# A change to a kernel

A Trainium2 kernel in Tile. Each change is traced through the code before it is run; then its result is given, and at the end why.

## The inputs

From the reference program:

~~~python
D_MODEL = 1024
BATCH = 1
SEQ = 512
DEPTH = 1
PLE_DIM = 256
GDN_HEADS = 4
GDN_DK = 128
GDN_DV = 128
CONV_WIDTH = 4
CHUNK = 64
DIFF_HEADS = 4
DIFF_D = 64
DIFF_DV = 2 * DIFF_D
Q_BLOCK = 128
ROPE_THETA = 500000.0
ROPE_DIM = DIFF_D // 4
N_EXPERTS = 32
TOP_K = 4
D_FF = D_MODEL
SWIGLU_LIMIT = 7.0
SWIGLU_ALPHA = 1.702
MOE_BLOCK = 128
DN_ALPHA = (2 * DEPTH) ** 0.25
DN_BETA = (8 * DEPTH) ** -0.25
LN_EPS = 1e-5
RMS_EPS = 1e-6
GDN_QK_W = GDN_HEADS * GDN_DK
GDN_V_W = GDN_HEADS * GDN_DV
DIFF_QK_W = DIFF_HEADS * 2 * DIFF_D
DIFF_V_W = DIFF_HEADS * DIFF_DV
MIX_W = GDN_V_W + DIFF_V_W
IN_SIZES = (GDN_QK_W, GDN_QK_W, GDN_V_W, GDN_V_W, GDN_HEADS, GDN_HEADS, DIFF_QK_W, DIFF_QK_W, DIFF_V_W)
IN_OFFSETS = tuple(int(o) for o in np.cumsum(IN_SIZES)[:-1])
IN_W = int(sum(IN_SIZES))
CONV_CH = 2 * GDN_QK_W + GDN_V_W
kernel_name = 'hybrid_gdn_diffattn_moe_deepnorm'
F32 = jnp.float32
_first_inputs = setup_inputs
_narrow_inputs = setup_inputs
~~~

The reference program's inputs, by name, type and shape:

~~~text
x: float32 [1, 512, 1024]
p: float32 [1, 1, 512, 256]
positions: int32 [1, 512]
w_in: float32 [1, 1024, 3592]
conv_w: float32 [1, 4, 1536]
a_log: float32 [1, 4]
dt_bias: float32 [1, 4]
gdn_norm_w: float32 [1, 128]
lam_q1: float32 [1, 64]
lam_k1: float32 [1, 64]
lam_q2: float32 [1, 64]
lam_k2: float32 [1, 64]
diff_norm_w: float32 [1, 128]
w_out: float32 [1, 1024, 1024]
ln1_g: float32 [1, 1024]
ln1_b: float32 [1, 1024]
router_w: float32 [1, 1024, 32]
router_b: float32 [1, 32]
w_gu: float32 [1, 32, 1024, 2048]
b_gu: float32 [1, 32, 2048]
w_down: float32 [1, 32, 1024, 1024]
b_down: float32 [1, 32, 1024]
ln2_g: float32 [1, 1024]
ln2_b: float32 [1, 1024]
ple_w: float32 [1, 256, 1024]
ple_gate_w: float32 [1, 1024, 1024]
ple_gate_b: float32 [1, 1024]
ln3_g: float32 [1, 1024]
ln3_b: float32 [1, 1024]
~~~

## The kernel

This version passes the check below. Parts that the changes do not touch are left out, as marked.

~~~python
import math
from contextlib import ExitStack
import numpy as np
import concourse.bass as bass
import concourse.tile as tile
from concourse import mybir
from concourse._compat import with_exitstack
F32 = mybir.dt.float32
F32R = mybir.dt.float32r
BF = mybir.dt.bfloat16
I32 = mybir.dt.int32
U32 = mybir.dt.uint32
AF = mybir.ActivationFunctionType
OP = mybir.AluOpType
# ... lines 15 to 17 left out
S = 512
D = 1024
NT = 4
NE = 32
# ... lines 22 to 24 left out
DN_ALPHA = 2.0 ** 0.25
# ... lines 26 to 30 left out
def build(ctx, tc, x, p, positions, w_in, conv_w, a_log, dt_bias, gdn_norm_w,
# ... lines 32 to 35 left out
    V, A, T, G, SY = nc.vector, nc.scalar, nc.tensor, nc.gpsimd, nc.sync
    cst = ctx.enter_context(tc.tile_pool(name="cst", bufs=1))
    s8 = ctx.enter_context(tc.tile_pool(name="s8", bufs=20))
    drp = ctx.enter_context(tc.tile_pool(name="drp", bufs=1, space=DRAM))
# ... lines 40 to 42 left out
    def slot(shape, dt=F32, name="b"):
# ... lines 44 to 48 left out
    def small(shape, name, bufs=1, dt=F32):
        return sm.tile(shape, dt, name=name, tag=name, bufs=bufs)
    def half(shape, name, dt=F32):
        return sm.tile(shape, dt, name=name, tag="h2", bufs=9)
    def const(shape, name, dt=F32):
        return cst.tile(shape, dt, name=name)
# ... lines 55 to 57 left out
        if dbg is not None and name in dbg:
            SY.dma_start(out=dbg[name], in_=ap)
    def rows(t, n, offset=0, parts=128):
# ... lines 61 to 100 left out
    G.iota(colf, pattern=[[1, 128]], base=0, channel_multiplier=0, allow_small_or_imprecise_dtypes=True)
    G.iota(pcol, pattern=[[0, 1]], base=0, channel_multiplier=1, allow_small_or_imprecise_dtypes=True)
    V.tensor_scalar(ident, colf, pcol, None, op0=OP.is_equal)
# ... lines 104 to 110 left out
        SY.dma_start(out=xt[t], in_=x[0, t * 128:(t + 1) * 128, :])
# ... lines 112 to 141 left out
    SY.dma_start(out=pvr[0:48, :], in_=conv_w[0].rearrange("t (b c) -> (t b) c", c=128))
    SY.dma_start(out=pvr[48:49, :], in_=gdn_norm_w)
    SY.dma_start(out=pvr[49:50, :], in_=diff_norm_w)
    SY.dma_start(out=wba, in_=wv[:, :, 2048:2056])
    SY.dma_start(out=posi, in_=positions.rearrange("o (t p) -> p (o t)", p=128), allow_slow_non_contiguous=True)
    for i, v in enumerate((lam_q1, lam_k1, lam_q2, lam_k2)):
        SY.dma_start(out=lamv[:, i, :], in_=rows(v, 64))
# ... lines 149 to 161 left out
    def setup():
# ... lines 163 to 165 left out
        G.iota(it(0), pattern=[[1, 2], [0, 64]], **fl)
        G.iota(it(1), pattern=[[1, 4], [0, 32]], **fl)
        G.iota(it(2), pattern=[[1, 8], [0, 16]], **fl)
        G.iota(it(3), pattern=[[0, 2], [1, 2], [0, 32]], **fl)
        G.iota(it(4), pattern=[[0, 4], [1, 2], [0, 16]], **fl)
        ps = bank([128, 512], name="pm")
# ... lines 172 to 178 left out
        V.scalar_tensor_tensor(tri, colf, pcol, blk1, op0=OP.is_ge, op1=OP.mult)
# ... lines 180 to 193 left out
        c1 = 6.28125
# ... lines 195 to 210 left out
        for i in range(2):
            V.scalar_tensor_tensor(lj[:, i], lamv[:, 2 * i], 1.0, lamv[:, 2 * i + 1], op0=OP.mult, op1=OP.mult,
                                   accum_out=ls[:, i:i + 1])
# ... lines 214 to 216 left out
    def evac_conv(nm, h, ps):
# ... lines 218 to 222 left out
        acc = half([128, S], "cacc") if nm == "gv" else st[0][:, h, :]
        A.activation(acc, ps, AF.Copy, scale=w(3))
# ... lines 225 to 238 left out
        ps = bank([128, S], name="pba")
# ... lines 240 to 250 left out
        ps = bank([128, 8, 8], name="pba2")
# ... lines 252 to 315 left out
        V.tensor_tensor(t, y, y, op=OP.mult)
        V.tensor_tensor(t, t, v, op=OP.mult)
        V.tensor_scalar(t, t, -0.5, 1.5, op0=OP.mult, op1=OP.add)
        V.tensor_tensor(y, y, t, op=OP.mult)
    def rsqrt(dst, v, scale, eps, k):
        V.tensor_scalar(v, v, scale, eps, op0=OP.mult, op1=OP.add)
        act(dst, v, AF.Ln)
        act(dst, dst, AF.Exp, scale=-0.5)
# ... lines 324 to 326 left out
    def gdn():
# ... lines 328 to 337 left out
        V.tensor_scalar(beta, beta, 0.5, 0.5, op0=OP.mult, op1=OP.add)
# ... lines 339 to 341 left out
        V.tensor_tensor(t1, t1, ldf, op=OP.min)
# ... lines 343 to 348 left out
        V.tensor_scalar(lam, lam, LAM_INIT, None, op0=OP.add)
        yield
        V.tensor_scalar(t2, t1, 2.0, None, op0=OP.add)
        V.reciprocal(t2, t2)
        V.tensor_tensor(t1, t1, t2, op=OP.mult)
        V.tensor_tensor(t2, t1, t1, op=OP.mult)
# ... lines 355 to 357 left out
        V.scalar_tensor_tensor(t3, t3, 1.0, t1, op0=OP.add, op1=OP.mult)
        V.tensor_scalar(t1, ldf, 0.0, None, op0=OP.max)
        V.scalar_tensor_tensor(ldf, t3, 2.0, t1, op0=OP.mult, op1=OP.add)
        V.scalar_tensor_tensor(ld, ld, -1.0, nea.unsqueeze(2).to_broadcast([128, 2, 8]), op0=OP.mult, op1=OP.mult)
        yield
        ps = bank([128, 2, 16], name="pg")
# ... lines 364 to 376 left out
        for j in range(len(jobs) + 1):
            nxt = None
            if j < len(jobs):
                h, src, dst, sc = jobs[j]
# ... lines 381 to 438 left out
        SY.dma_start(out=Dg, in_=dgd[0].rearrange("r u j c -> (r u) j c"))
# ... lines 440 to 452 left out
        SY.dma_start(out=dgd[1].rearrange("r u m i -> (r u) m i"), in_=DX)
        SY.dma_start(out=dgd[2].rearrange("r u i m -> (r u) i m"), in_=DX2)
        for r in range(8):
            b = slice(16 * r, 16 * r + 16)
            SY.dma_start(out=XT[b, :, b], in_=dgd[1, r].rearrange("u m i -> m u i"))
            SY.dma_start(out=X[b, :, b], in_=dgd[2, r].rearrange("u i m -> i u m"))
        yield
        for lev, msk in ((0, m32), (1, m64)):
            cur = None
            for q in range(5):
                nxt = None
                if q < 4:
                    us = quads[q]
                    nl = half([128, 4, 128], "E")
                    G.tensor_tensor(nl, NA[:, us], msk.unsqueeze(1).to_broadcast([128, 4, 128]), op=OP.mult)
                    ps = four(lambda u: nl[:, u - 4 * q], lambda u: X[:, u], q, "pny")
                    ny = half([128, 4, 128], "EG")
                    A.activation(ny, ps, AF.Copy)
# ... lines 471 to 483 left out
        for q in (0, 2, 1, 3):
# ... lines 485 to 494 left out
            A.activation(Vt, pv_, AF.Copy)
# ... lines 496 to 499 left out
            A.activation(WT[:, us], ps2, AF.Copy)
# ... lines 501 to 503 left out
        for c in range(8):
            vn, pw = {}, {}
            if c:
                for pr in range(2):
                    u = pr * 8 + c
                    pw[pr] = bank([128, 128], name="pws")
                    for hp in range(2):
                        b = slice(hp * 64, hp * 64 + 64)
# ... lines 512 to 515 left out
            for pr in range(2):
                u = pr * 8 + c
                if c:
                    vn[pr] = small([128, 128], "vn", 4)
# ... lines 520 to 522 left out
            if c < 7:
                for pr in range(2):
                    u = pr * 8 + c
                    ps = [bank([128, 128], name="pS") for _ in range(2)]
                    for hp in range(2):
                        b = slice(hp * 64, hp * 64 + 64)
                        T.matmul(ps[hp], KDc[b, u, :], vn[pr][b, :], start=True, stop=True)
                    s2 = small([128, 2, 128], "St", 4)
# ... lines 531 to 543 left out
            for pr in range(2):
# ... lines 545 to 547 left out
                if c:
                    for hp in range(2):
                        b = slice(hp * 64, hp * 64 + 64)
                        T.matmul(po[b, :], Qu[:, u, b], s_[:, hp, :], start=True, stop=False, skip_group_check=True)
                T.matmul(po, QK[:, u], v_, start=c == 0, stop=True, skip_group_check=True)
                A.activation(O[c // 2][:, pr, c % 2, :], po, AF.Copy)
                scr = half([128, 128], "scr")
                A.activation(scr, po, AF.Square, accum_out=ssq[:, (c // 2) * 4 + pr * 2 + c % 2:(c // 2) * 4 + pr * 2 + c % 2 + 1])
# ... lines 556 to 562 left out
    def rope_T(hf, st, dstd, nm):
# ... lines 564 to 568 left out
        for tp in range(2):
# ... lines 570 to 574 left out
            m = small([128, 4, 2, 4, 8], "rm", 1)
# ... lines 576 to 579 left out
            V.tensor_tensor(x1, m[:, 0], m[:, 1], op=OP.subtract)
# ... lines 581 to 587 left out
        for h in range(2):
            A.activation(dstd[0][:, 2 * hf + h, :], pst[h], AF.Copy)
# ... lines 590 to 596 left out
    def att_score(i, h):
# ... lines 598 to 603 left out
        mx = small([128, 2], "mx", 4)
        sums = small([128, 2], "sums", 4)
        pss = []
        for c in range(2):
            b = slice(c * 64, c * 64 + 64)
# ... lines 609 to 617 left out
        for c in range(2):
            act(pr[c][:, :n], pss[c][:, :n], AF.Exp, bias=mx[:, c:c + 1], scale=0.125, accum_out=sums[:, c:c + 1])
        yield
        V.reciprocal(sums, sums)
        V.tensor_scalar(sums[:, 1:2], sums[:, 1:2], lam, -1.0, op0=OP.mult, op1=OP.mult)
        V.tensor_scalar(pr[1][:, :n], pr[1][:, :n], sums[:, 1:2], None, op0=OP.mult)
        V.scalar_tensor_tensor(pr[0][:, :n], pr[0][:, :n], sums[:, 0:1], pr[1][:, :n], op0=OP.mult, op1=OP.add)
# ... lines 625 to 627 left out
    def att_av(i, h):
# ... lines 629 to 632 left out
        ps = bank([128, S], name="paT")
# ... lines 634 to 636 left out
        A.activation(aT[:, :n * 128], ps[:, :n * 128], AF.Copy)
# ... lines 638 to 643 left out
    def finish_heads(i, src, scol, pre):
        rs = small([128, 4], "rs", 2)
        rsqrt(rs, scol, 1.0 / 128.0, 1e-6, 4)
        on = half([128, 4, 128], "on")
        V.tensor_tensor(on, src, rs.unsqueeze(2).to_broadcast([128, 4, 128]), op=OP.mult)
# ... lines 649 to 651 left out
        ps = bank([128, 4, 128], name="poT")
# ... lines 653 to 656 left out
        if pre == "d":
            A.activation(ot[:, 0, 4:8, :], ps, AF.Copy, scale=dnw)
            V.scalar_tensor_tensor(ot[:, 1, 4:8, :], ps, dnw, ot[:, 0, 4:8, :], op0=OP.mult, op1=OP.subtract)
        else:
# ... lines 661 to 666 left out
            A.activation(ot[:, 0, 0:4, :], g, AF.Copy)
            V.tensor_tensor(ot[:, 1, 0:4, :], g, ot[:, 0, 0:4, :], op=OP.subtract)
        done.add((pre + "T", i))
    def gdn_out():
# ... lines 671 to 673 left out
        G.tensor_scalar(ZT[0], ZT[0], gnw, None, op0=OP.mult)
# ... lines 675 to 685 left out
    def att_avs():
        while ("dv", 1) not in done:
            yield
        for i in range(NT):
            sc = small([128, 4], "asq", 2)
            for h in range(4):
# ... lines 692 to 694 left out
                A.activation(scr, PO[i][:, h], AF.Square, accum_out=sc[:, h:h + 1])
# ... lines 696 to 704 left out
    def layer_norm(r, gb, dst, eng, halves=False):
        st = small([128, 2, 6], "bst", 2)
        mv = small([128, 2], "bmv", 2)
        rs = small([128, 1], "brs", 2)
# ... lines 709 to 712 left out
        if not halves:
            V.tensor_scalar(r, r, mv[:, 0:1], rs, op0=OP.subtract, op1=OP.mult)
            V.tensor_tensor(r, r, gb[:, 0], op=OP.mult)
            eng.tensor_tensor(dst, r, gb[:, 1], op=OP.add)
            return
        nb = small([128, 1], "bnb")
        V.tensor_scalar(nb, mv[:, 0:1], rs, -1.0, op0=OP.mult, op1=OP.mult)
        for n in range(2):
            c = slice(n * 512, n * 512 + 512)
            if n == 0:
                V.tensor_scalar(r[:, c], r[:, c], rs, nb, op0=OP.mult, op1=OP.add)
            else:
                A.activation(r[:, c], r[:, c], AF.Identity, scale=rs, bias=nb)
        for n in range(2):
            c = slice(n * 512, n * 512 + 512)
            V.tensor_tensor(r[:, c], r[:, c], gb[:, 0, c], op=OP.mult)
            V.tensor_tensor(dst[:, c], r[:, c], gb[:, 1, c], op=OP.add)
    h1d = drp.tile([S, D], F32, name="h1d")
    acc = drp.tile([S, D], F32, name="acc")
    RW = pconst([128, 8, NE], "RW")
    rb = pconst([128, NE], "rb")
    e32 = pconst([128, NE], "e32")
    OHK = pconst([128, NT, TOPK, NE], "OHK")
    Msk = pconst([128, NT, NE], "Msk", BF)
    GE = const([128, NT, NE], "GE")
# ... lines 738 to 740 left out
    tok = const([128, NT, NE, 5], "tok", BF)
    selb = const([128, 64], "selb", F32R)
    fold = const([128, 64], "fold")
    def raw_src(uid):
        e, n = divmod(uid, 12)
        if e == NE:
            if n == 0:
                return ple_w[0].rearrange("(k p) f -> p k f", p=128)
            kh, ch = divmod(n - 1, 2)
            return ple_gate_w[0].rearrange("(k p) f -> p k f", p=128)[:, 4 * kh:4 * kh + 4, ch * 512:ch * 512 + 512]
        if n < 8:
            ch, kh = divmod(n, 2)
            col = (0, 1024, 512, 1536)[ch]
            return w_gu[0, e].rearrange("(k p) f -> p k f", p=128)[:, 4 * kh:4 * kh + 4, col:col + 512]
        kh, ch = divmod(n - 8, 2)
        return w_down[0, e].rearrange("(k p) f -> p k f", p=128)[:, 4 * kh:4 * kh + 4, ch * 512:ch * 512 + 512]
    NU = NE * 12 + 5
    RAWS, PAIRS = 12, 4
    raw = [None] * RAWS
    def mload(uid, eng=SY):
        if uid < NU:
            i = uid % RAWS
            if raw[i] is None:
                raw[i] = slot([128, 4, 512], name="mr")
            r = raw[i] if uid != NE * 12 else raw[i].rearrange("p (a b) f -> p a (b f)", a=2)
            eng.dma_start(out=r, in_=raw_src(uid))
    slots = const([128, 256], "slots", BF)
    bias = const([128, 2, 512], "bias", F32R)
    dbias = const([128, 512], "dbias", F32R)
    def bias_load():
        braw = slot([128, 3, 512], name="braw")
        for hl in range(2):
            for par in range(2):
                b = slice(hl * 64 + par * 32, hl * 64 + par * 32 + 32)
                SY.dma_start(out=braw[b, 0:2], in_=b_gu[0].rearrange("e (t q f) -> e t q f", t=2, q=2)[:, :, par, :])
                SY.dma_start(out=braw[b, 2], in_=b_down[0, :, par * 512:par * 512 + 512])
        return braw
    def bias_split(braw):
        btmp = slot([128, 3, 512], F32R, name="btmp")
        V.tensor_scalar(braw[:, 1], braw[:, 1], 1.0, None, op0=OP.add)
        A.activation(btmp, braw, AF.Copy)
        for dst, c in ((bias, slice(0, 2)), (dbias, 2)):
            A.activation(dst[0:64], btmp[0:64, c], AF.Copy)
            V.tensor_sub(dst[64:128], braw[64:128, c], btmp[64:128, c])
    def late_loads():
        while ("dk", 1) not in done:
            yield
        SY.dma_start(out=RW, in_=router_w[0].rearrange("(k p) e -> p k e", p=128))
        SY.dma_start(out=rb, in_=rows(router_b, NE))
        G.iota(e32, pattern=[[1, NE]], base=0, channel_multiplier=0, allow_small_or_imprecise_dtypes=True)
        V.tensor_scalar(trs, colf, pcol, None, op0=OP.is_gt)
# ... lines 792 to 794 left out
        V.tensor_copy(tok[:, :, :, 1], pcol.to_broadcast([128, NT * NE]).rearrange("p (a b) -> p a b", a=NT))
        V.tensor_scalar(upper, pcol, 64.0, None, op0=OP.is_ge)
# ... lines 797 to 799 left out
        V.tensor_scalar(selb, colf[:, 0:64], p64[:, 1:2], None, op0=OP.is_equal)
        V.tensor_scalar(fold, colf[:, 0:64], p64[:, 1:2], None, op0=OP.is_equal)
        V.tensor_copy(slots[:, 0:128], colf)
        V.tensor_scalar(slots[:, 128:256], colf, 128.0, None, op0=OP.add)
        while ("dv", 0) not in done:
            yield
        gb = slot([128, 2, D], name="ln1")
        SY.dma_start(out=gb[:, 0], in_=rows(ln1_g, D))
        SY.dma_start(out=gb[:, 1], in_=rows(ln1_b, D))
        lnp[1] = gb
# ... lines 810 to 816 left out
    def mix_out():
# ... lines 818 to 824 left out
        for i in range(NT):
            xr = slot([128, 2, D], name="xr")
            SY.dma_start(out=xr[:, 0], in_=x[0, i * 128:(i + 1) * 128, :])
# ... lines 828 to 833 left out
            for n in range(2):
# ... lines 835 to 843 left out
                V.scalar_tensor_tensor(r[:, n * 512:(n + 1) * 512], xr[:, 0, n * 512:(n + 1) * 512], DN_ALPHA,
                                       ps.rearrange("p a b -> p (a b)"), op0=OP.mult, op1=OP.add)
            layer_norm(r, lnp[1], xr[:, 0], V if i == NT - 1 else G, i == NT - 1)
            A.dma_start(out=h1d[i * 128:(i + 1) * 128, :], in_=xr[:, 0])
            G.dma_start(out=acc[i * 128:(i + 1) * 128, :], in_=xr[:, 0])
            ready.append((i, xr))
            yield
    def routes():
        for i in range(NT):
# ... lines 853 to 858 left out
            for g in range(2):
# ... lines 860 to 862 left out
                A.activation(hT[:, 4 * g:4 * g + 4, :], ps, AF.Copy)
            yield
            ps = bank([128, NE], name="plg")
            for k in range(8):
                T.matmul(ps, hT[:, k, :], RW[:, k, :], start=k == 0, stop=k == 7)
            lg = small([128, NE], "lg", 2)
            v8 = small([128, 8], "v8", 2)
            i8 = small([128, 8], "i8", 2, U32)
            f4 = small([128, 4], "f4", 2)
# ... lines 872 to 875 left out
            V.tensor_tensor(OHK[:, i], e32.unsqueeze(1).to_broadcast([128, TOPK, NE]),
                            f4.unsqueeze(2).to_broadcast([128, TOPK, NE]), op=OP.is_equal)
            with nc.allow_low_precision("sums of four zeros and ones"):
                V.tensor_reduce(Msk[:, i], OHK[:, i].rearrange("p k e -> p e k"), axis=AX.X, op=OP.add)
            nv = small([128, 2], "nv", 2)
            V.tensor_scalar(nv[:, 0:1], v8[:, 0:1], -1.0, None, op0=OP.mult)
            act(lg, lg, AF.Exp, bias=nv[:, 0:1])
            V.scalar_tensor_tensor(GE[:, i], lg, 1.0, Msk[:, i], op0=OP.mult, op1=OP.mult, accum_out=nv[:, 1:2])
            V.reciprocal(nv[:, 1:2], nv[:, 1:2])
            V.tensor_scalar(GE[:, i], GE[:, i], nv[:, 1:2], 1.0 / DN_ALPHA, op0=OP.mult, op1=OP.mult)
# ... lines 886 to 909 left out
    ps = bank([128, NT, NE], name="prk")
    for t in range(NT):
        T.matmul(ps[:, t], trs, Msk[:, t], start=True, stop=t == 0)
        for t2 in range(t):
            T.matmul(ps[:, t], onb, Msk[:, t2], start=False, stop=t2 == t - 1)
    pc = bank([128, NE], name="pcn")
    for t in range(NT):
        T.matmul(pc, onb, Msk[:, t], start=t == 0, stop=t == NT - 1)
    cnt = const([1, NE], "cnt", I32)
    V.tensor_copy(cnt, pc[0:1, :])
    cmax = const([1, 1], "cmax", I32)
    V.tensor_reduce(cmax, pc[0:1, :], axis=AX.X, op=OP.max)
    ft = half([1, 256], "ft")
# ... lines 923 to 929 stand in the diff
    V.tensor_scalar(big[:, 0], pc[0:1, :], 64.5, None, op0=OP.is_lt)
    V.tensor_scalar(big[:, 1], pc[0:1, :], 128.5, None, op0=OP.is_lt)
# ... lines 932 to 938 stand in the diff
    V.tensor_scalar(rkm, rkm, -1.0, None, op0=OP.add)
    V.tensor_scalar(gat[:, 1], pc, 64.5, 64.0, op0=OP.is_lt, op1=OP.mult)
    V.tensor_scalar(gat[:, 0], gat[:, 1], 1.0, None, op0=OP.mult)
    V.tensor_scalar(gat[:, 1], gat[:, 1], upper, None, op0=OP.mult)
    pre.close()
    ctx.enter_context(tc.manual_schedule())
    s2 = ctx.enter_context(tc.tile_pool(name="s2", bufs=1))
    pq = ctx.enter_context(tc.tile_pool(name="pq", bufs=1, space=PSUM))
    def small(shape, name, bufs=1, dt=F32):
        return s2.tile(shape, dt, name=name, tag=name, bufs=bufs)
    rkm2 = small([128, NT, NE], "rkm2")
    V.tensor_tensor(rkm2, rkm, gat[:, 0].unsqueeze(1).to_broadcast([128, NT, NE]), op=OP.add)
    V.tensor_scalar(gat[:, 0], gat[:, 1], 64.0, 4096.0, op0=OP.mult, op1=OP.add)
    V.tensor_scalar(gat[:, 1], gat[:, 1], -64.0, 8192.0, op0=OP.mult, op1=OP.add)
    A.preload_act_table_set("silu_and_others")
    PG, PY, PT, OV = ([pq.tile([128, 512], F32, name=n + str(i)) for i in range(2)] for n in ("pg", "py", "pt", "ov"))
# ... lines 955 to 967 left out
    def mm_bias(ps, e, t, par, start=True):
        T.matmul(ps, lhs_bias(e, par), bias[:, t, :], start=start, stop=False)
    xg = small([128, D], "xg")
    G.memset(xg, 0.0)
    xa = [small([128, 2, 4, 128], "xa%d" % i, dt=F32R) for i in range(3)]
    yt = small([128, D], "yt")
    def turned(e, i):
        return xa[(4 * e + i) % 3]
    ovg = small([128, D], "ovg")
    sb = [small([128, 512], "s"), ovg[:, 0:512]]
    sT = ovg[:, 512:768].rearrange("p (a b) -> p a b", a=4)
    ovT = [small([128, 2, 4, 128], "ovT%d" % i, dt=F32R) for i in range(2)]
    def slot_table(nm):
        t = small([128, 7], nm)
        return t[:, 0:3].bitcast(I32), t[:, 3:5], t[:, 5:7]
    ovi = slot_table("ovi")
    tabs = [slot_table("idx%d" % i) for i in range(3)]
    oh = small([128, NT, 256], "oh", 1, BF)
    def one_hot(e, eng=G):
        for t in range(NT):
            for c, r in ((slice(0, 64), rkm), (slice(64, 256), rkm2)):
                eng.tensor_scalar(oh[:, t, c], slots[:, c], r[:, t, e:e + 1], None, op0=OP.is_equal)
    def table(e, oh, ps, idx, parts=(0, 5)):
        p0, p1 = parts
        ps = ps[:, 0:10].rearrange("p (a b) -> p a b", a=2)
        for j in range(2):
            for t in range(NT):
                T.matmul(ps[:, j, p0:p1], oh[:, t, 128 * j:128 * j + 128], tok[:, t, e, p0:p1], start=t == 0, stop=t == NT - 1)
        if p0 == 0:
            f = idx[2]
            V.tensor_reduce(f, ps[:, :, 0:2], axis=AX.X, op=OP.add)
            for i, c in ((0, 0), (2, 1)):
                V.tensor_scalar(idx[0][:, i:i + 1], f[:, 0:1], gat[:, c, e:e + 1], None, op0=OP.add)
            V.tensor_scalar(idx[0][:, 1:2], f[:, 1:2], 4096.0, None, op0=OP.add)
        if p1 == 5:
            V.tensor_reduce(idx[1], ps[:, :, 2:5], axis=AX.X, op=OP.add)
    def scatter_rows(at, src):
        G.indirect_dma_start(out=acc, out_offset=bass.IndirectOffsetOnAxis(ap=at, axis=0), in_=src, in_offset=None,
                             bounds_check=S - 1, oob_is_err=False, compute_op=OP.add)
    def gather_rows(at, dst):
        G.indirect_dma_start(out=dst, out_offset=None, in_=h1d,
                             in_offset=bass.IndirectOffsetOnAxis(ap=at, axis=0),
                             bounds_check=S - 1, oob_is_err=False)
    def turn4(src, ps):
        ps = ps.rearrange("p (a b) -> p a b", a=4)
        for d in range(4):
            T.transpose(ps[:, d], src[:, d * 128:(d + 1) * 128], ident)
    def parts(ps, dst, scale=None):
        ps = ps.rearrange("p (a b) -> p a b", a=4)
        if scale is None:
            A.activation(dst[:, 0], ps, AF.Copy)
            V.tensor_sub(dst[:, 1], ps, dst[:, 0])
        else:
            A.activation(dst[:, 0], ps, AF.Copy, scale=scale)
            V.scalar_tensor_tensor(dst[:, 1], ps, scale, dst[:, 0], op0=OP.mult, op1=OP.subtract)
    def split_T(src, dst, scale=None, ps=None):
        turn4(src, ps)
        parts(ps, dst, scale)
    C7 = 11.914 / (1.0 + math.exp(-11.914))
    SW = 1.702
    def silu(ps, s):
        A.activation(s, ps, AF.Silu, scale=SW)
    def act_of(s, ps, a):
        V.tensor_scalar(ps, ps, -6.0, 8.0, op0=OP.max, op1=OP.min)
        V.scalar_tensor_tensor(a, s, C7, ps, op0=OP.min, op1=OP.mult)
    ENG = [mybir.EngineType.PE, mybir.EngineType.Activation, mybir.EngineType.DVE, mybir.EngineType.Pool]
    ALL = ENG + [mybir.EngineType.SP]
    def more_x():
        for h in range(2):
            split_T(ovg[:, h * 512:(h + 1) * 512], ovT[h], ps=OV[h])
    def more_mm(e, j, lhs, hl):
        m, i = divmod(j, 2)
        if j < 8:
            if i == 0:
                mm_bias(OV[m % 2], e, m % 2, m // 2)
            mm_unit(OV[m % 2], lhs, hl, False, i == 1)
        else:
            if m == 4:
                T.matmul(OV[i], lhs_bias(e, i), dbias, start=True, stop=False)
            mm_unit(OV[i], lhs, hl, False, m == 5)
    def more_act(m):
        a = yt[:, (m // 2) * 512:(m // 2) * 512 + 512]
        if m % 2 == 0:
            silu(OV[0], a)
        else:
            act_of(a, OV[1], a)
    def more_y(i, idx):
        A.activation(ovg[:, i * 512:(i + 1) * 512], OV[i], AF.Copy, scale=idx[1][:, 1:2])
        if i == 1:
            scatter_rows(idx[0][:, 1:2], ovg)
    pairs = [[slot([128, 4, 512], F32R, name=n) for n in ("mh", "ml")] for _ in range(2)]
    for u in range(RAWS):
        if raw[u] is None:
            mload(u, A)
    pairs += [[slot([128, 4, 512], F32R, name=n) for n in ("mh", "ml")] for _ in range(PAIRS - 2)]
    def hi_of(uid):
        if uid < NU:
            A.activation(pairs[uid % PAIRS][0], raw[uid % RAWS], AF.Copy)
    def lo_of(uid):
        if uid < NU:
            hi, lo = pairs[uid % PAIRS]
            V.tensor_tensor(lo, raw[uid % RAWS], hi, op=OP.subtract)
    def ahead(u):
        hi_of(u + 3)
        lo_of(u + 2)
    def find(e):
        idx = tabs[e % 3]
        table(e, oh, PT[1], idx, (0, 5) if e else (0, 2))
        gather_rows(idx[0][:, 0:1], xg)
    def x_turn(e, h):
        if e < NE:
            turn4(xg[:, h * 512:(h + 1) * 512], PT[h])
    def x_part(e, h, k):
        if e < NE:
            ps, d = PT[h].rearrange("p (a b) -> p a b", a=4), turned(e, h)
            if k == 0:
                A.activation(d[:, 0], ps, AF.Copy)
            else:
                V.tensor_sub(d[:, 1], ps, d[:, 0])
    def evac_y(e):
        if e >= 0:
            for c in range(2):
                A.activation(yt[:, c * 512:(c + 1) * 512], PY[c], AF.Copy, scale=tabs[e % 3][1][:, 0:1])
    def add_y(e):
        if e >= 0:
            for i in (0, 2):
                scatter_rows(tabs[e % 3][0][:, i:i + 1], yt)
    def next_tables(e):
        if e + 1 < NE:
            find(e + 1)
        if e + 2 < NE:
            one_hot(e + 2)
    def few(e):
        u0 = 12 * e
        x, aT = [turned(e, 0), turned(e, 1)], [turned(e, 2), turned(e, 3)]
        for t in x:
            G.tensor_copy(t[:, 0, :, 64:128], t[:, 1, :, 0:64])
        G.tensor_scalar(aT[1][:, 1], aT[1][:, 0], 0.0, None, op0=OP.mult)
        for j in range(10):
            m, i = divmod(j, 2)
            prev = (m - 1) // 2
            if j and i == 0:
                A.activation(sb[(m - 1) % 2], PG[(m - 1) % 2], AF.Copy)
            ps = PT[(m - 1) % 2][:, 0:256].rearrange("p (a b) -> p a b", a=4)
            if j in (3, 7):
                silu(ps, sT)
            if j in (5, 9):
                a = aT[prev]
                act_of(sT, ps, sT)
                A.activation(a[:, 0, :, 0:64], sT, AF.Copy, scale=1.0 / SW)
                V.scalar_tensor_tensor(a[:, 0, :, 64:128], sT, 1.0 / SW, a[:, 0, :, 0:64], op0=OP.mult, op1=OP.subtract)
            ahead(u0 + j)
            hl = pairs[(u0 + j) % PAIRS]
            if j < 8:
                acc_, lhs, b = PG[m % 2], x[i], (lhs_bias(e, m // 2, 64), bias[:, m % 2, :])
            else:
                acc_, lhs, b = PY[i], aT[0], (lhs_bias(e, i, 64), dbias)
# ... lines 1125 to 1132 left out
    def many(e):
        u0 = 12 * e
        x, aT = [turned(e, 0), turned(e, 1)], [turned(e, 2), turned(e, 3)]
        for j in range(10):
            m, i = divmod(j, 2)
            prev = (m - 1) // 2
            if j in (2, 6):
                silu(PG[0], sb[prev])
            if j in (4, 8):
                act_of(sb[prev], PG[1], sb[prev])
            if j in (5, 9):
                parts(PT[prev], aT[prev], 1.0 / SW)
            ahead(u0 + j)
            hl = pairs[(u0 + j) % PAIRS]
            if j < 8:
                if i == 0:
                    mm_bias(PG[m % 2], e, m % 2, m // 2)
                mm_unit(PG[m % 2], x[i], hl, False, i == 1)
            else:
                T.matmul(PY[i], lhs_bias(e, i), dbias, start=True, stop=False, skip_group_check=True)
                mm_unit(PY[i], aT[0], hl, False, False, skip_group_check=True)
# ... lines 1154 to 1157 left out
    def over(e):
        u0 = 12 * e
        x, aT = [turned(e, 0), turned(e, 1)], [turned(e, 2), turned(e, 3)]
        idx = tabs[e % 3]
        pair = lambda j: pairs[(u0 + j) % PAIRS]
        beyond = lambda k: more_mm(e, k, ovT[k % 2 if k < 8 else k // 2 - 4], pair(k))
        for j in range(10):
            m, i = divmod(j, 2)
            prev = (m - 1) // 2
            if j in (2, 6):
                silu(PG[0], sb[prev])
            if j in (4, 8):
                act_of(sb[prev], PG[1], sb[prev])
            if j in (3, 5, 7, 9):
                more_act((j - 3) // 2)
            if j == 8:
                parts(PG[0], ovT[0], 1.0 / SW)
            if j in (5, 9):
                parts(PT[prev], aT[prev], 1.0 / SW)
            if j == 0:
                hi_of(u0 + 3)
            elif j > 1:
                hi_of(u0 + j + 2)
            lo_of(u0 + j + 2)
            if j < 8:
                if i == 0:
                    mm_bias(PG[m % 2], e, m % 2, m // 2)
                mm_unit(PG[m % 2], x[i], pair(j), False, i == 1)
            else:
                T.matmul(PY[i], lhs_bias(e, i), dbias, start=True, stop=False, skip_group_check=True)
                mm_unit(PY[i], aT[0], pair(j), False, False, skip_group_check=True)
            if j in (4, 8):
                turn4(sb[prev], PT[prev])
            if j == 7:
                turn4(yt[:, 0:512], PG[0])
            if j == 0:
                more_x()
            else:
                beyond(j - 1)
            if j == 9:
                turn4(yt[:, 512:1024], PG[1])
                parts(PG[1], ovT[1], 1.0 / SW)
                hi_of(u0 + 12)
                for k in (9, 10, 11):
                    beyond(k)
                    if k > 9:
# ... lines 1204 to 1210 stand in the diff
                x_turn(e + 1, 1)
            ahead(u0 + 10 + i)
# ... lines 1213 to 1249 stand in the diff
        G.tensor_copy(tok[:, :, :, 2], GE)
        G.tensor_tensor(r, GE, tok[:, :, :, 2], op=OP.subtract)
        G.tensor_copy(tok[:, :, :, 3], r)
# ... lines 1253 to 1269 stand in the diff
                T.transpose(ps[:, t], pin[:, t, k * 128:(k + 1) * 128], ident)
            A.activation(pT[k][:, 0], PT[k], AF.Copy)
            V.tensor_sub(pT[k][:, 1], PT[k], pT[k][:, 0])
        return pT
    def stats(sums, r, h, st):
        V.bn_stats(st[:, h], r[:, h * 512:(h + 1) * 512])
        if h == 1:
            V.bn_aggr(sums[:, 0:2], st.rearrange("p a b -> p (a b)"))
    def stats3(sums, r):
        V.tensor_scalar(sums[:, 1:2], sums[:, 0:1], -1.0 / D, None, op0=OP.mult)
        A.activation(yt, r, AF.Square, bias=sums[:, 1:2], accum_out=sums[:, 2:3])
    def scale_of(sums, third, fill=()):
        yi = sums[:, 6:8].bitcast(I32)
        t, z, nb = (sums[:, i:i + 1] for i in range(3, 6))
        v = sums[:, 2:3] if third else sums[:, 1:2]
        fill = list(fill)
        def more():
            if fill:
                fill.pop(0)()
        V.tensor_scalar(v, v, 0.5 / D if third else 0.5, 0.5e-5 / DN_ALPHA ** 2, op0=OP.mult, op1=OP.add)
        more()
        V.tensor_scalar(yi[:, 0:1], v.bitcast(I32), 1, None, op0=OP.logical_shift_right)
        more()
        V.tensor_scalar(yi[:, 1:2], yi[:, 0:1], -1.0, float(0x5EF759DF - 2 ** 31), op0=OP.mult, op1=OP.add)
        y = yi[:, 1:2].bitcast(F32)
        for _ in range(3):
            V.scalar_tensor_tensor(t, y, v, y, op0=OP.mult, op1=OP.mult)
            V.scalar_tensor_tensor(z, t, -1.5, y, op0=OP.add, op1=OP.mult)
            y = z
        if third == 2:
            V.tensor_tensor(nb, sums[:, 1:2], z, op=OP.mult)
    def norm_pool(sums, r, gb, dst):
        for h in range(2):
            c = slice(h * 512, h * 512 + 512)
            A.activation(r[:, c], r[:, c], AF.Identity, scale=sums[:, 4:5], bias=sums[:, 5:6])
            for k in range(2):
                G.tensor_tensor(r[:, c], r[:, c], gb[k][:, c], op=(OP.mult, OP.add)[k])
            SY.dma_start(out=dst[:, c], in_=r[:, c])
    def norm_half(sums, r, gb, h, k, third):
        c = slice(h * 512, h * 512 + 512)
        if k == 0:
            V.scalar_tensor_tensor(r[:, c], r[:, c], sums[:, 1:2] if third else sums[:, 0:1], gb[0][:, c],
                                   op0=OP.add if third else OP.subtract, op1=OP.mult)
        else:
            V.scalar_tensor_tensor(r[:, c], r[:, c], sums[:, 4:5], gb[1][:, c], op0=OP.mult, op1=OP.add)
    def tail():
        u0 = 12 * NE
# ... lines 1317 to 1356 stand in the diff
            nb[0] += 1
            return banks[(nb[0] - 1) % 6]
        cols = oh.rearrange("p a b -> p (a b)").bitcast(F32)[:, 0:NT * 16 + 24]
        sums, fsums = ([cols[:, 16 * t + 8 * i:16 * t + 8 * i + 8] for t in range(NT)] for i in range(2))
        tl["st"] = [cols[:, NT * 16 + 12 * i:NT * 16 + 12 * i + 12].rearrange("p (a b) -> p a b", a=2) for i in range(2)]
        def turn(t, h):
            hTs[t, h] = ring[nb[1] % 5]
            nb[1] += 1
            split_T(hx[t][:, h * 512:(h + 1) * 512], hTs[t, h], ps=PT[h])
        def gate(t, c, kh):
            if kh == 0:
                pz[t, c] = bank()
                T.matmul(pz[t, c], lhs_bias(0, 0), tl["gb"][:, c, :], start=True, stop=False)
            mm_unit(pz[t, c], hTs[t, kh], wg[2 * kh + c], False, kh == 1)
        def squash(t, c):
            A.activation(th[t][:, c * 512:(c + 1) * 512], pz[t, c], AF.Tanh, scale=0.5)
        def layer_in(t, c=None):
            cs_ = slice(0, D) if c is None else slice(c * 512, c * 512 + 512)
            z, r = th[t][:, cs_], hx[t][:, cs_]
            col = fsums[t][:, 3:4] if c else fsums[t][:, 0:1]
            V.scalar_tensor_tensor(z, z, 1.0, ple[t][:, cs_], op0=OP.add, op1=OP.mult)
            V.scalar_tensor_tensor(r, r, 1.0, z, op0=OP.mult, op1=OP.add, accum_out=col)
            if c:
                V.tensor_tensor(fsums[t][:, 0:1], fsums[t][:, 0:1], col, op=OP.add)
        by_sums = set()
        def halves(t, third):
            m, gb = (fsums if third else sums)[t], tl["ln3" if third else "ln2"]
# ... lines 1384 to 1392 stand in the diff
                layer_in(t, "pq".index(o))
            elif o == "S":
                for h in range(2):
                    stats(sums[t], hx[t], h, tl["st"][0])
            elif o == "R":
                by_sums.add(t)
                stats3(fsums[t], hx[t])
            elif o in "uv":
                stats(fsums[t], hx[t], "uv".index(o), tl["st"][1])
            elif o == "N":
                scale_of(sums[t], 0, halves(t, False))
            elif o == "M":
                scale_of(fsums[t], 2)
            elif o == "W":
                scale_of(fsums[t], int(t in by_sums), halves(t, True))
            elif o in "ij":
                norm_half(sums[t], hx[t], tl["ln2"], "ij".index(o), 1, False)
            elif o in "TU":
                turn(t, "TU".index(o))
            elif o == "F":
                layer_in(t)
            elif o == "O":
                norm_pool(fsums[t], hx[t], tl["ln3"], dst)
            elif o in "xy":
                h = "xy".index(o)
                norm_half(fsums[t], hx[t], tl["ln3"], h, 1, False)
# ... lines 1419 to 1425 stand in the diff
    G.memset(ovg, 0.0)
    gate_parts()
    one_hot(0, V)
    find(0)
    gather_rows(tabs[0][0][:, 1:2], ovg)
    hi_of(0)
    hi_of(1)
    for i in range(2):
        lo_of(i)
        mload(i + RAWS)
    hi_of(2)
    table(0, oh, PT[0], tabs[0], (2, 5))
    one_hot(1, V)
    for h in range(2):
        x_turn(0, h)
# ... lines 1441 to 1446 stand in the diff
        evac_y(e - 1)
        for q in range(5):
            with tc.If(form == 2) as rest:
                next(bodies[0])
            with rest.Else():
                with tc.If(form == 1) as rest:
                    next(bodies[1])
                with rest.Else():
                    next(bodies[2])
            for i in range(2):
                mload(12 * e + 2 * q + 2 + i + RAWS)
            if q == 0:
                add_y(e - 1)
                next_tables(e)
            if q == 3:
# ... lines 1462 to 1468 stand in the diff
        'ln2_g', 'ln2_b', 'ple_w', 'ple_gate_w', 'ple_gate_b', 'ln3_g', 'ln3_b']
def kernel(**inputs):
    import concourse.bacc as bacc
    from concourse.bass_utils import run_bass_kernel_spmd
    nc = bacc.Bacc("TRN2", target_bir_lowering=False, num_devices=1)
    arrays, args = {}, []
    for name in _INS:
        a = np.ascontiguousarray(inputs[name])
        arrays[f"in_{name}_dram"] = a
        args.append(nc.dram_tensor(f"in_{name}_dram", a.shape, mybir.dt.from_np(a.dtype), kind="ExternalInput").ap())
    args.append(nc.dram_tensor("out_0_dram", (1, S, D), F32, kind="ExternalOutput").ap())
    with tile.TileContext(nc) as tc:
# ... lines 1481 to 1483 left out
~~~

## The check

Each version is built for the chip and then run in the instruction-level simulator with its race detector on. The run must end, and the outputs must be finite and agree with the reference within bounds. A version can fail by a data race, a semaphore race, a deadlock, NaN or inf, wrong values, a read of memory that it has not written, or a refusal by the build. The simulator fills memory that was never written with NaN and refuses most reads of bytes that still belong to an earlier tile. Tile gives a tile its slot at its first write; tiles of one tag take their slots in the order in which the code first writes them, while other ready work may be reordered; a deadlock over slots is found when the kernel is built. The race detector takes semaphore waits and drains, with what follows from them, as order. Queue order serves between TensorE's matmuls and transposes, except in the row-tile case below; on another engine it does not order a compute instruction's write after an earlier compute instruction's read, whatever the distance. It also counts as data races, when nothing orders them, two engines on one PSUM bank and 32-partition quadrant, reads included; two matmuls from different row tiles of one tiling mode into one bank and quadrant; and two Pool instructions in which different Q7 cores both read or both write the same 16 partitions, the cores being counted from each operand's start partition. A wait on an engine's compute instruction covers its earlier compute instructions. Most reads of SBUF or PSUM bytes last written under another tensor's name are refused, padding included.

## Change 1, to the kernel above

~~~diff
--- before.py
+++ after.py
@@ -923,7 +923,7 @@
     big = ft[:, 0:64].rearrange("p (a b) -> p a b", a=2)
     fm, fw = (ft[:, i:i + 33].rearrange("p (a b) -> p a b", a=3) for i in (64, 128))
     fp = ft[:, 192:195]
-    forms = const([1, 3], "forms", I32)
+    forms = const([1, 4], "forms", I32)
     for i in range(11):
         G.memset(fw[:, :, i], 4.0 ** i)
     G.memset(fm, 0.0)
@@ -932,7 +932,8 @@
     V.tensor_tensor(ft[:, 64:64 + NE], big[:, 0], big[:, 1], op=OP.add)
     V.tensor_tensor(fm, fm, fw, op=OP.mult)
     V.tensor_reduce(fp, fm, axis=AX.X, op=OP.add)
-    V.tensor_copy(forms, fp)
+    V.tensor_copy(forms[:, 0:3], fp)
+    V.tensor_scalar(forms[:, 3:4], cmax, 256.5, None, op0=OP.is_lt)
     rkm = const([128, NT, NE], "rkm")
     gat = const([128, 2, NE], "gat")
     V.scalar_tensor_tensor(rkm, ps, 1.0, Msk, op0=OP.add, op1=OP.mult)
@@ -1204,7 +1205,7 @@
                         more_y(k - 10, idx)
             if i:
                 yield
-    def last_units(e):
+    def last_units(e, between=lambda: None):
         u0, a = 12 * e, turned(e, 3)
         for i in range(2):
             if i == 0:
@@ -1213,37 +1214,38 @@
             x_part(e + 1, 1, i)
             mload(u0 + 12 + i + RAWS)
             mm_unit(PY[i], a, pairs[(u0 + 10 + i) % PAIRS], False, True, skip_group_check=True)
+            if i == 0:
+                between()
         if e + 1 < NE:
             gather_rows(tabs[(e + 1) % 3][0][:, 1:2], ovg)
     def count(e, engines=ENG):
         return nc.values_load(cnt[0:1, e:e + 1], engines=engines)
-    def all_more(cmax):
-        qr, qs = raw[5], pairs[3]
+    def all_more():
+        qr, qs = raw[5], pairs[(12 * NE - 3) % PAIRS]
         ovr = small([128, NT], "ovr")
-        with tc.If(cmax > 256):
-            for e in range(NE):
-                n = count(e, ALL)
-                for j in (2, 3):
-                    with tc.If(n > 128 * j):
-                        V.tensor_scalar(ovr, rkm[:, :, e], -128.0 * (j - 1), None, op0=OP.add)
-                        for t in range(NT):
-                            V.tensor_scalar(oh[:, t], slots, ovr[:, t:t + 1], None, op0=OP.is_equal)
-                        table(e, oh, OV[0], ovi)
-                        gather_rows(ovi[0][:, 1:2], ovg)
-                        for u in range(12):
-                            SY.dma_start(out=qr, in_=raw_src(12 * e + u))
-                            A.activation(qs[0], qr, AF.Copy)
-                            V.tensor_sub(qs[1], qr, qs[0])
-                            if u == 0:
-                                more_x()
-                            more_mm(e, u, ovT[u % 2 if u < 8 else u // 2 - 4], qs)
-                            if u % 2 and u < 8:
-                                more_act(u // 2)
-                            if u == 7:
-                                for h in range(2):
-                                    split_T(yt[:, h * 512:(h + 1) * 512], ovT[h], 1.0 / SW, ps=OV[h])
-                            if u >= 10:
-                                more_y(u - 10, ovi)
+        for e in range(NE):
+            n = count(e, ALL)
+            for j in (2, 3):
+                with tc.If(n > 128 * j):
+                    V.tensor_scalar(ovr, rkm[:, :, e], -128.0 * (j - 1), None, op0=OP.add)
+                    for t in range(NT):
+                        V.tensor_scalar(oh[:, t], slots, ovr[:, t:t + 1], None, op0=OP.is_equal)
+                    table(e, oh, OV[0], ovi)
+                    gather_rows(ovi[0][:, 1:2], ovg)
+                    for u in range(12):
+                        SY.dma_start(out=qr, in_=raw_src(12 * e + u))
+                        A.activation(qs[0], qr, AF.Copy)
+                        V.tensor_sub(qs[1], qr, qs[0])
+                        if u == 0:
+                            more_x()
+                        more_mm(e, u, ovT[u % 2 if u < 8 else u // 2 - 4], qs)
+                        if u % 2 and u < 8:
+                            more_act(u // 2)
+                        if u == 7:
+                            for h in range(2):
+                                split_T(yt[:, h * 512:(h + 1) * 512], ovT[h], 1.0 / SW, ps=OV[h])
+                        if u >= 10:
+                            more_y(u - 10, ovi)
     tl = {}
     def gate_parts():
         r = yt[:, 0:NT * NE].rearrange("p (a b) -> p a b", a=NT)
@@ -1253,17 +1255,17 @@
         G.tensor_tensor(tok[:, :, :, 4], r, tok[:, :, :, 3], op=OP.subtract)
     def gate_bias(br):
         gb = small([128, 2, 512], "xg", dt=F32R)
-        btm = ovT[0].rearrange("p a b c -> p a (b c)")
-        V.tensor_copy(btm, br)
-        V.tensor_copy(gb[0:64], btm[0:64])
-        V.tensor_sub(gb[64:128], br[64:128], btm[64:128])
+        btm = xa[2].rearrange("p a b c -> p a (b c)")
+        G.tensor_copy(btm, br)
+        G.tensor_copy(gb[0:64], btm[0:64])
+        G.tensor_tensor(gb[64:128], br[64:128], btm[64:128], op=OP.subtract)
         tl["gb"] = gb
     def load_ln(nm, g, b, t):
         tl[nm] = t
         SY.dma_start(out=t[0], in_=rows(g, D))
         SY.dma_start(out=t[1], in_=rows(b, D))
     def turn_p(pin):
-        pT = [xa[k].rearrange("p a b c -> p a (b c)") for k in range(2)]
+        pT = [r.rearrange("p a b c -> p a (b c)") for r in (xa[0], ovT[0])]
         for k in range(2):
             ps = PT[k].rearrange("p (a b) -> p a b", a=4)
             for t in range(NT):
@@ -1317,40 +1319,57 @@
         two = lambda r: r.rearrange("p (a b) f -> p a (b f)", a=2)
         free = lambda i: [two(raw[i])[:, j] for j in range(2)]
         pin = raw[5].rearrange("p a f -> p (a f)")[:, 0:NT * 256].rearrange("p (t f) -> p t f", t=NT)
+        ple, hx = free(10) + free(11), free(8) + free(9)
+        for t in range(NT):
+            SY.dma_start(out=hx[t], in_=acc[128 * t:128 * t + 128, :])
         SY.dma_start(out=pin, in_=p[0, 0].rearrange("(t q) f -> q t f", q=128))
         br = raw[6][:, 0:2]
         G.memset(br, 0.0)
         for r in (0, 64):
             G.dma_start(out=br[r:r + 1].rearrange("a b c -> a (b c)"), in_=ple_gate_b)
         load_ln("ln2", ln2_g, ln2_b, free(7))
-        evac_y(NE - 1)
-        add_y(NE - 1)
-        pT = turn_p(pin)
-        ple, hx = free(10) + free(11), free(8) + free(9)
+        idx = tabs[(NE - 1) % 3]
+        where = ovT[1].rearrange("p a b c -> p a (b c)")
+        at = small([128, 2, 2], "ovr")
+        for k, c in ((0, 0), (1, 1)):
+            V.tensor_scalar(at[:, 0, k:k + 1], idx[2][:, 0:1], gat[:, c, NE - 1:NE], None, op0=OP.add)
+        V.tensor_scalar(at[:, 1], at[:, 0], -256.0, None, op0=OP.add)
+        for h in range(2):
+            w = where[:, 0, h * 256:h * 256 + 256]
+            V.tensor_scalar(where[:, 1, h * 256:h * 256 + 256], slots, at[:, h, 0:1], None, op0=OP.is_equal)
+            V.scalar_tensor_tensor(w, slots, at[:, h, 1:2], where[:, 1, h * 256:h * 256 + 256], op0=OP.is_equal, op1=OP.add)
+        pT = []
+        last_units(NE - 1, lambda: pT.extend(turn_p(pin)))
+        yp = [small([128, D], n, dt=F32R) for n in ("yt", "ovg")]
+        for c in range(2):
+            cs_ = slice(c * 512, c * 512 + 512)
+            A.activation(yp[0][:, cs_], PY[c], AF.Copy, scale=idx[1][:, 0:1])
+            V.scalar_tensor_tensor(yp[1][:, cs_], PY[c], idx[1][:, 0:1], yp[0][:, cs_], op0=OP.mult, op1=OP.subtract)
         wp = [two(w) for w in pairs[u0 % PAIRS]]
-        for t in range(NT):
+        def last_y(t):
             for c in range(2):
-                ps = (PG + OV)[(2 * t + c) % 4]
-                n = 0
+                cs_, ps = slice(c * 512, c * 512 + 512), (PY, OV)[t % 2][c]
                 for k in range(2):
-                    for (a, w) in ((0, wp[0]), (1, wp[0]), (0, wp[1])):
-                        T.matmul(ps, pT[k][:, a, t * 128:(t + 1) * 128], w[:, k, c * 512:(c + 1) * 512],
-                                 start=n == 0, stop=n == 5)
-                        n += 1
-                A.activation(ple[t][:, c * 512:(c + 1) * 512], ps, AF.Copy, scale=0.5 / DN_ALPHA)
+                    T.matmul(ps, where[:, 0, t * 128:t * 128 + 128], yp[k][:, cs_], start=k == 0, stop=k == 1)
+                if t == 0:
+                    V.tensor_tensor(hx[t][:, cs_], hx[t][:, cs_], ps, op=OP.add)
+                else:
+                    A.activation(raw[6][:, 2 + c], ps, AF.Copy)
+                    G.tensor_tensor(hx[t][:, cs_], hx[t][:, cs_], raw[6][:, 2 + c], op=OP.add)
+        def ppl(t, c):
+            n = 0
+            for k in range(2):
+                for (a, w) in ((0, wp[0]), (1, wp[0]), (0, wp[1])):
+                    T.matmul(PG[c], pT[k][:, a, t * 128:(t + 1) * 128], w[:, k, c * 512:(c + 1) * 512],
+                             start=n == 0, stop=n == 5)
+                    n += 1
+            A.activation(ple[t][:, c * 512:(c + 1) * 512], PG[c], AF.Copy, scale=0.5 / DN_ALPHA)
         gate_bias(br)
-        all_more(nc.values_load(cmax[0:1, 0:1], engines=ALL))
-        for t in range(NT):
-            SY.dma_start(out=hx[t], in_=acc[128 * t:128 * t + 128, :])
-        lo_of(u0 + 2)
-        for u in range(3, 5):
-            hi_of(u0 + u)
-            lo_of(u0 + u)
         load_ln("ln3", ln3_g, ln3_b, free(0))
         wg = [pairs[(u0 + 1 + i) % PAIRS] for i in range(4)]
         th = free(1) + free(2)
         hTs, pz = {}, {}
-        ring = [xa[2], ovT[0], ovT[1], xa[0], xa[1]]
+        ring = [xa[1], ovT[0], xa[0], xa[2], ovT[1]]
         banks = PY + OV + PG
         nb = [0, 0]
         def bank():
@@ -1384,9 +1403,17 @@
             return [lambda h=h: norm_half(m, hx[t], gb, h, 0, third and t in by_sums) for h in range(2)]
         for step in TAIL:
             t, o = int(step[1]), step[0]
-            dst = out[0, t * 128:(t + 1) * 128, :]
+            dst = out[0, t % NT * 128:(t % NT + 1) * 128, :]
             if o in "abcd":
                 gate(t, *divmod("abcd".index(o), 2))
+            elif o in "PQ":
+                ppl(t, "PQ".index(o))
+            elif o == "Y":
+                last_y(t)
+            elif o == "H":
+                hi_of(u0 + t)
+            elif o == "K":
+                lo_of(u0 + t)
             elif o in "gh":
                 squash(t, "gh".index(o))
             elif o in "pq":
@@ -1419,7 +1446,7 @@
                 c = slice(h * 512, h * 512 + 512)
                 (SY, A)[h].dma_start(out=dst[:, c], in_=hx[t][:, c])
     TAIL = (
-        "S0 N0 i0 j0 T0 U0 S1 N1 a0 b0 i1 j1 c0 T1 U1 d0 g0 h0 S2 N2 i2 j2 a1 b1 F0 R0 c1 T2 U2 d1 "
+        "P0 Y0 S0 Q0 H3 N0 P1 Q1 Y1 i0 j0 K2 P2 Q2 Y2 T0 U0 P3 Q3 Y3 H4 K3 a0 c0 S1 K4 N1 b0 i1 j1 d0 T1 U1 g0 h0 S2 N2 i2 j2 a1 b1 F0 R0 c1 T2 U2 d1 "
         "g1 h1 S3 N3 M0 i3 j3 O0 a2 b2 F1 R1 c2 T3 U3 d2 g2 h2 M1 O1 F2 R2 a3 b3 g3 M2 O2 p3 u3 c3 "
         "d3 h3 q3 v3 W3 x3 y3 "
     ).split()
@@ -1441,6 +1468,8 @@
         for k in range(2):
             x_part(0, h, k)
     words = [nc.values_load(forms[0:1, i:i + 1], engines=ENG, min_val=0, max_val=4 ** 11 - 1) for i in range(3)]
+    small_all = nc.values_load(forms[0:1, 3:4], engines=ALL, min_val=0, max_val=1)
+    small_all = {g: small_all for g in ALL}
     for e in range(NE):
         form = (words[e // 11] >> (2 * (e % 11))) & 3
         bodies = few(e), many(e), over(e)
@@ -1462,7 +1491,13 @@
                 x_turn(e + 1, 0)
                 for i in range(2):
                     x_part(e + 1, 0, i)
-        last_units(e)
+            if q == 1 and e == NE - 1:
+                tc.switch_hint(small_all, 2, "all_more")
+        if e < NE - 1:
+            last_units(e)
+    for arm in tc.Switch(small_all, 2, "all_more"):
+        if arm == 0:
+            all_more()
     tail()
 _INS = ['x', 'p', 'positions', 'w_in', 'conv_w', 'a_log', 'dt_bias', 'gdn_norm_w', 'lam_q1', 'lam_k1', 'lam_q2',
         'lam_k2', 'diff_norm_w', 'w_out', 'ln1_g', 'ln1_b', 'router_w', 'router_b', 'w_gu', 'b_gu', 'w_down', 'b_down',
~~~

### Trace

1. The hunks in order.
   - `forms` grows to [1,4] I32. Column 3 gets `cmax < 256.5`.
   - `last_units` gains `between`, called after the i=0 matmuls.
   - `all_more` loses its `If(cmax > 256)` and takes `qs = pairs[(12 * NE - 3) % PAIRS]`.
   - `gate_bias` moves to Pool and uses `xa[2]` as scratch.
   - `turn_p` writes `xa[0]` and `ovT[0]`.
   - `tail` loads `hx` from `acc` first and builds `where` in `ovT[1]` and `at` in tag "ovr". It calls `last_units(NE-1)` and makes new tiles of tags "yt" and "ovg". The last expert's scatter becomes one-hot matmuls.
   - `ring` is reordered, and `TAIL` gains the steps P, Q, Y, H and K.
   - `small_all`, `switch_hint` and `Switch` are added. `last_units` leaves the loop for e=31.

2. Does `forms` carry the right flag? `cmax` is a [1,1] I32 tile written by `tensor_reduce`. For cmax=256 the compare gives 1, and for 257 it gives 0. Arm 0 runs `all_more`, so the polarity is right. VectorE computes in fp32, which is exact for these counts. The internals of `Switch` are not printed, and the verdict does not rest on them.

3. Does `all_more`, now ahead of the last units, damage live data?
   - 12*32-3 = 381, and 381 % 4 = 1. The last units use uids 382 and 383, which are pairs 2 and 3. Uid 384, already rounded by `hi_of`, is in pair 0.
   - Pair 1 held uid 381, which j=9 consumed, and `hi_of(385)` comes later, in `ahead(u0 + 10)`... corrected at once: `ahead(u)` calls `hi_of(u + 3)`, so 382 gives 385. That is still after `all_more`.
   - `raw[5]` last held uid 377, since uids 384 to 388 land in raws 0 to 4.
   - The open `PY` groups are untouched, because `all_more` uses `OV`. The suspicion closes.

4. Which `xa` buffers are live at e=31? `turned(31,0)` is 124%3 = 1, `turned(31,1)` is 2, `turned(31,2)` is 0 and `turned(31,3)` is 1. At the last units only `xa[1]` is still to be read. `turn_p` into `xa[0]` and `gate_bias` into `xa[2]` therefore hit buffers whose matmuls precede them in the code. Tile's tracking orders those write-after-read pairs.

5. Is the Pool work in `gate_bias` legal? `br`, `btm` and `gb` are SBUF tiles, so no operand is in PSUM. `G.tensor_tensor` in `last_y` reads `raw[6][:, 2 + c]`, which ScalarE filled from PSUM. `br` covers only `raw[6][:, 0:2]`, so the two do not overlap.

6. Does the `where` arithmetic hold?
   - `at[:,0]` is `idx[2][:, 0:1]` plus the gate offset, and `at[:,1]` is the same minus 256.
   - `slots` holds 0 to 255, so h=0 covers tokens 0 to 255 and h=1 covers 256 to 511.
   - For `few`, `gat[:,0]` starts from 64\*upper\*64+4096 and sends padding far out of range. One compare per column is then enough.
   - `where[:, 0]` is the sum of both compares. It is written in F32R for the matmul.

7. The new tiles in old tags: who still uses the old ones?
   - "ovr": the earlier `ovr` is used only inside `all_more`, which is traced before `tail`. The slot can be released.
   - "xg": the old `xg` is last read by the transposes of `x_turn`, which return at once for e=32. `gb` can follow.
   - "ovg": the old `ovg` is used by `more_x`, `more_y`, `sb` and `sT` and by the gather in `last_units`, which `if e + 1 < NE` skips at e=31. No step of `tail` names it.
   - "yt": `yp = [small([128, D], n, dt=F32R) for n in ("yt", "ovg")]` binds only `yp`. The name `yt` still means the first tile.

8. Is the first `yt` accessed after `yp[0]` is first written?
   - `stats3`, which the diff leaves unchanged, has `A.activation(yt, r, AF.Square, bias=sums[:, 1:2], accum_out=sums[:, 2:3])`.
   - It is called at `elif o == "R"`. `TAIL` contains R0, R1 and R2, all after the line that creates `yp`.
   - So the last accessor of the old `yt` is R2, while the first write of `yp[0]` is `A.activation(yp[0][:, cs_], PY[c], ...)`, ahead of the whole `TAIL` loop.

9. Can the slot serve both?
   - `small` calls `s2.tile(..., tag=name, bufs=bufs)` with bufs=1, so tag "yt" has one slot. The old tile is released only after all its accessors, R2 among them. `yp[0]` needs that slot at its first write.

10. Could the scheduler run R0 to R2 early?
    - R0 reads `hx[0]` and `fsums[0]`. F0 makes them from `hx[0]`, which Y0 updates by `V.tensor_tensor(hx[t][:, cs_], hx[t][:, cs_], ps, op=OP.add)`.
    - `ps` comes from a matmul whose moving operand is `yp[k][:, cs_]`, with k=0 being `yp[0]`.
    - The chain is `yp[0]` write, Y0 matmul, `hx[0]`, F0, R0, release of the old `yt`, `yp[0]` write. This is a cycle in the data, whatever order is chosen. `manual_schedule` does not loosen it.

11. Did the passing version have this cycle? It had a single tile in tag "yt", with `evac_y`, `add_y` and `stats3` all on that tile. No second claimant existed, so the cycle is new.

12. The `ring` against `TAIL`.
    - The ring is `[xa[1], ovT[0], xa[0], xa[2], ovT[1]]`. T0 takes ring[0] = `xa[1]`, and U0 takes ring[1] = `ovT[0]`.
    - `pT[1]` is also `ovT[0]`, and `TAIL` runs "T0 U0 P3 Q3". P3 and Q3 then read `pT[1][:, a, 384:512]`, which U0 has overwritten with the transposed `hx[0]`.
    - Tile orders the accesses, so this is no race. `ple[3]` would be finite and wrong.
    - `ovT[1]`, which holds `where`, is taken only at T2, after Y3, so that one is sound.

13. Banks in `tail`: P and Q use `PG`, and Y uses `PY` and `OV` alternately. `PY` is evacuated into `yp` before Y0 rewrites it. Tile tracks each reuse.

14. Weighing: two faults stand. The wrong `ple[3]` would show only in a run. The single slot of tag "yt" is requested while its holder has later accessors that depend on the requester. That is certain on every schedule and is met when the build allocates slots. The forecast is a slot deadlock at build.

Verdict before the run: it deadlocks (chance of passing: 4 in 100).

### Result

The version deadlocked.

~~~text
DeadlockException: Deadlock detected!
Tile yt_48661 (needed by I-48663, InstActivation from kernel.py::1346) is waiting for a slot of tag 'yt' (without tag= or offset=, a tile's tag is its name) of pool 's2' (bufs=1); all of that tag's slots are held by yt_3885.
If the tiles on a line above must be live at the same time, raise bufs= for their tag or give some of them another tag.
  line 1515, in kernel: with tile.TileContext(nc) as tc:
~~~

## Trying a fix

Steps 8 to 10 hold: `yt_3885` is the first `yt`, kept by `stats3`, and `yt_48661` is `yp[0]`, whose first write is I-48663 in one-slot tag 'yt'. `stats3` needs scratch from the newer tile. Step 12's `ring` overwrite is mended too.

~~~diff
--- before.py
+++ after.py
@@ -1259,5 +1259,5 @@
         G.tensor_copy(btm, br)
         G.tensor_copy(gb[0:64], btm[0:64])
-        G.tensor_tensor(gb[64:128], br[64:128], btm[64:128], op=OP.subtract)
+        V.tensor_sub(gb[64:128], br[64:128], btm[64:128])
         tl["gb"] = gb
     def load_ln(nm, g, b, t):
@@ -1280,5 +1280,5 @@
     def stats3(sums, r):
         V.tensor_scalar(sums[:, 1:2], sums[:, 0:1], -1.0 / D, None, op0=OP.mult)
-        A.activation(yt, r, AF.Square, bias=sums[:, 1:2], accum_out=sums[:, 2:3])
+        A.activation(tl["sq"], r, AF.Square, bias=sums[:, 1:2], accum_out=sums[:, 2:3])
     def scale_of(sums, third, fill=()):
         yi = sums[:, 6:8].bitcast(I32)
@@ -1342,4 +1342,5 @@
         last_units(NE - 1, lambda: pT.extend(turn_p(pin)))
         yp = [small([128, D], n, dt=F32R) for n in ("yt", "ovg")]
+        tl["sq"] = yp[0]
         for c in range(2):
             cs_ = slice(c * 512, c * 512 + 512)
@@ -1370,5 +1371,5 @@
         th = free(1) + free(2)
         hTs, pz = {}, {}
-        ring = [xa[1], ovT[0], xa[0], xa[2], ovT[1]]
+        ring = [xa[1], xa[2], xa[0], ovT[0], ovT[1]]
         banks = PY + OV + PG
         nb = [0, 0]
~~~

The old `yt` now ends before `yp[0]`; R0 follows Y3, the last reader of `yp[0]`. U0 takes `xa[2]`, and `ovT[0]` waits until U1, after Q3. The subtraction from partition 64 leaves Pool: counted from its start, cores 0 to 3 would serve partitions that cores 4 to 7 serve in the next full-width Pool work. The F32R square scratch and the unprinted `Switch` remain the risks; passing is likelier than not. Chance of passing: 76 in 100.

The patched version passed the check.

The run confirms the four hunks together; the patched version was not run on a chip. The patch cures the slot cycle: no access to the old `yt` follows `yp[0]`. R0 now also waits for Y3's reads of `yp[0]`. The `ring` hunk and the move of the subtraction to VectorE were not tested alone, so neither is proven necessary. The latter gives up part of the change's move to Pool.

## Why change 1 failed

`small` gives each tile a tag equal to its name, with `bufs=1`, and one slot serves a later tile only once every access to the earlier one is done. The code gives the slot count; the release rule is Tile's. Before the change the tag had a single tile, which protected `stats3`.

The `ring` fault follows another rule: a buffer may be handed on only after its last reader in program order. Tile orders the overwrite and the later read, but the read then takes the new data.

On a chip. The build stops while the instructions are being ordered, so no program exists and nothing reaches a chip.

On a chip. The build stops while the instructions are being ordered, so no program exists and nothing reaches a chip.

The trace in hindsight. Steps 8 to 10 decided it.

Step 6 is right that padding goes out of range, and its "One compare per column is then enough" holds only if a column means one of the two columns of `at`: for a `few` expert `gat[:, 0]` is 4096 on lower and 8192 on upper partitions, and `gat[:, 1]` the reverse. The code needs both compares, since each covers one half of the partitions.

Step 5 checks the Pool work of `gate_bias` only for operands in PSUM. It does not count the Q7 cores of the subtraction that starts at partition 64, so it leaves the hazard between cores open.

Step 12's second fault was never run by itself, but the lines support it. The patched version lacks it: its ring gives U0 `xa[2]`, and `ovT[0]` goes to U1, after Q3. Step 2 left the internals of `Switch` open. They remain unprinted, though the patched version passed with the `Switch` in place.

To carry over. When a change makes a new tile under a tag whose slots (here one, by `bufs=1`) are all held by earlier tiles, look for every later use of those tiles, helper functions that captured their names included, and check whether any must wait, directly or through other work, for an access to the new tile.
